# A change to a kernel

A Trainium2 kernel in Tile. Each change is traced through the code before it is run; then its result is given, and at the end why.

## The inputs

From the reference program:

~~~python
D_MODEL = 1024
BATCH = 1
SEQ = 512
DEPTH = 2
GRID_W = 64
CTX_LEN = 256
N_MIXERS = 2
N_RET_LAYERS = (DEPTH + 1) // 2
N_DIFF_LAYERS = DEPTH // 2
RET_HEADS = 4
RET_DK = D_MODEL // RET_HEADS
RET_DV = 2 * RET_DK
RET_CHUNK = 128
RET_IN = 2 * RET_HEADS * RET_DK + 3 * RET_HEADS * RET_DV
DIFF_HEADS = 8
DIFF_D = D_MODEL // (2 * DIFF_HEADS)
DIFF_Q_BLOCK = 128
FFN_HIDDEN = ((8 * D_MODEL // 3 + 127) // 128) * 128
CONV_W = 3
ROPE_BASE = 10000.0
EPS = 1e-6
kernel_name = "hybrid_retention_diffattn_dit"
_drawn_inputs = setup_inputs
def setup_inputs(seed: int = 0) -> dict:
    key = jax.random.key(seed)
    ks = jax.random.split(key, 24)
    f32 = jnp.float32
    nrm = lambda k, s, sc: jax.random.normal(k, s, f32) * sc
    base_logit = jnp.log(2.0 ** (5.0 + jnp.arange(RET_HEADS, dtype=f32)) - 1.0)
    return {
        "x": nrm(ks[0], (BATCH, SEQ, D_MODEL), 1.0),
        "c": nrm(ks[1], (BATCH, D_MODEL), 1.0),
        "ctx": nrm(ks[2], (BATCH, CTX_LEN, D_MODEL), 1.0),
        "c_ctx": nrm(ks[3], (D_MODEL,), 1.0),
        "ada_w": nrm(ks[4], (DEPTH, D_MODEL, 6 * D_MODEL), 0.5 * D_MODEL ** -0.5),
        "ada_b": nrm(ks[5], (DEPTH, 6 * D_MODEL), 0.02),
        "norm_g": 1.0 + nrm(ks[6], (DEPTH, 4, D_MODEL), 0.1),
        "ret_w_in": nrm(ks[7], (N_RET_LAYERS, D_MODEL, RET_IN), D_MODEL ** -0.5),
        "ret_w_out": nrm(ks[8], (N_RET_LAYERS, RET_HEADS * RET_DV, D_MODEL), (RET_HEADS * RET_DV) ** -0.5),
        "ret_decay_f": base_logit + nrm(ks[9], (N_RET_LAYERS, RET_HEADS), 0.05),
        "ret_decay_b": base_logit + nrm(ks[10], (N_RET_LAYERS, RET_HEADS), 0.05),
        "diff_w_in": nrm(ks[11], (N_DIFF_LAYERS, D_MODEL, 3 * D_MODEL), D_MODEL ** -0.5),
        "diff_w_out": nrm(ks[12], (N_DIFF_LAYERS, D_MODEL, D_MODEL), D_MODEL ** -0.5),
        "diff_lq1": nrm(ks[13], (N_DIFF_LAYERS, DIFF_D), 0.1),
        "diff_lk1": nrm(ks[14], (N_DIFF_LAYERS, DIFF_D), 0.1),
        "diff_lq2": nrm(ks[15], (N_DIFF_LAYERS, DIFF_D), 0.1),
        "diff_lk2": nrm(ks[16], (N_DIFF_LAYERS, DIFF_D), 0.1),
        "diff_subln": 1.0 + nrm(ks[17], (N_DIFF_LAYERS, 2 * DIFF_D), 0.1),
        "ffn_w_up": nrm(ks[18], (DEPTH, D_MODEL, 2 * FFN_HIDDEN), D_MODEL ** -0.5),
        "ffn_conv_w": nrm(ks[19], (DEPTH, CONV_W, FFN_HIDDEN), CONV_W ** -0.5),
        "ffn_conv_b": nrm(ks[20], (DEPTH, FFN_HIDDEN), 0.02),
        "ffn_w_down": nrm(ks[21], (DEPTH, FFN_HIDDEN, D_MODEL), FFN_HIDDEN ** -0.5),
    }
def setup_inputs(seed=0):
    import zlib
    import numpy as np
    out = dict(_drawn_inputs(seed))
    spreads = {}
    factors = {'diff_lq1': 4.972,
     'diff_lk1': 7.7,
     'diff_lq2': 4.893,
     'diff_lk2': 6.9,
     'ffn_conv_b': 7.842}
    for name, (base, spread) in spreads.items():
        noise = np.random.default_rng([zlib.crc32(name.encode()), seed]).standard_normal(out[name].shape)
        drawn = base * np.exp(spread * noise) if base else spread * noise
        out[name] = __import__('jax').numpy.asarray(drawn.astype(out[name].dtype))
    for name, factor in factors.items():
        out[name] = (out[name] * factor).astype(out[name].dtype)
    return out
~~~

## The kernel

This version passes the check below. Parts that the changes do not touch are left out, as marked.

~~~python
import math
from contextlib import ExitStack
import concourse.bass as bass
import concourse.tile as tile
from concourse import mybir
from concourse.masks import make_identity
from concourse._compat import with_exitstack
F32 = mybir.dt.float32
F32R = mybir.dt.float32r
BF16 = mybir.dt.bfloat16
AF = mybir.ActivationFunctionType
ALU = mybir.AluOpType
AX = mybir.AxisListType
PSUM = bass.MemoryType.PSUM
DRAM = bass.MemoryType.DRAM
P = 128
D = 1024
KT = 8
SEQ = 512
CTX = 256
NF = 22
EPS = 1e-6
AHEAD = 300
LAM_INIT = 0.8 - 0.6 * math.exp(-0.3)
@with_exitstack
def tile_hybrid_backbone(ctx: ExitStack, tc: tile.TileContext, A, out, dbg=None):
    nc = tc.nc
    ctx.enter_context(tc.manual_schedule(engines={mybir.EngineType.SP, mybir.EngineType.PE}))
    cst = ctx.enter_context(tc.tile_pool(name="cst", bufs=1))
    wp = ctx.enter_context(tc.tile_pool(name="wp", bufs=1))
    sp = ctx.enter_context(tc.tile_pool(name="sp", bufs=1))
    stp = ctx.enter_context(tc.tile_pool(name="stp", bufs=1))
    dr = ctx.enter_context(tc.tile_pool(name="dr", bufs=1, space=DRAM))
    def s2(dt=F32, shape=(P, 512), name="s2"):
        return sp.tile(list(shape), dt, tag="s2", name=name, bufs=31)
    def s6(dt=F32, shape=(P, 1536), name="s6"):
        return sp.tile(list(shape), dt, tag="s6", name=name, bufs=16)
    def t2(shape=(P, 512), dt=F32, name="t2"):
        return sp.tile(list(shape), dt, tag="t2", name=name, bufs=6)
# ... lines 40 to 46 left out
    def load_raw(src, big=False):
        raw = s6(name="wraw")[:, :1024] if big else wp.tile([P, 1024], F32, tag="wraw", name="wraw", bufs=3)
        nc.sync.dma_start(out=raw if len(src.shape) == 2 else raw.rearrange("p (a b) -> p a b", a=2), in_=src)
        return raw
    class W:
        def __init__(self, src, late=False, eng=None, big=False):
            raw = load_raw(src, big)
            with tc.high_priority(offset=AHEAD):
                self.make(raw, late, eng)
        def make(self, raw, late, eng):
            if late == "s6":
                self.n = 1024
                self.H, self.L = [s6(F32R, name="wlH")], [s6(F32R, name="wlL")]
                split(self.H[0][:, :1024], self.L[0][:, :1024], raw, eng)
            elif late:
                self.n = 512
                self.H = [s2(F32R, name="wlH") for _ in range(2)]
                self.L = [s2(F32R, name="wlL") for _ in range(2)]
                for i in range(2):
                    split(self.H[i], self.L[i], raw[:, i * 512 : i * 512 + 512], eng)
            else:
                self.n = 1024
                self.H = [wp.tile([P, 1024], F32R, tag="wH", name="wH", bufs=2)]
                self.L = [wp.tile([P, 1024], F32R, tag="wL", name="wL", bufs=2)]
                split(self.H[0], self.L[0], raw, eng)
        def __call__(self, c, n):
            i, o = divmod(c, self.n)
            return self.H[i][:, o : o + n], self.L[i][:, o : o + n]
    def mm3(ps, l, r, first, last):
        nc.tensor.matmul(ps, l[0], r[0], start=first, stop=False)
        nc.tensor.matmul(ps, l[0], r[1], start=False, stop=False)
        nc.tensor.matmul(ps, l[1], r[0], start=False, stop=last)
# ... lines 79 to 84 left out
    csil = cst.tile([P, KT, 2], F32, name="csil")
# ... lines 86 to 90 left out
    sel = cst.tile([4, 2], F32, name="sel")
    adab = cst.tile([P, 2, 6, KT], F32, name="adab")
    gn = cst.tile([P, 2, 4, KT], F32, name="gn")
    cw = cst.tile([P, 2, NF, 4], F32, name="cw")
# ... lines 95 to 112 left out
    h1d = dr.tile([768, D], F32, name="h1d")
# ... lines 114 to 135 left out
        if chunk in (1, 4):
            nc.vector.scalar_tensor_tensor(out=m, in0=m, scalar=1.0, in1=gn[:, layer, 0 if chunk == 1 else 2, :],
                                           op0=ALU.add, op1=ALU.mult)
        if chunk in (2, 5):
# ... lines 140 to 142 left out
        ps = psp.tile([P, 512], F32, tag="b", name="psg")
# ... lines 144 to 147 left out
    def load_gate(layer, chunk, v):
        i = layer * 4 + (0 if chunk == 2 else 2) + v
        g = [s2(name="G"), s2(name="G")]
        row = gd[i].rearrange("a b -> (a b)")
# ... lines 152 to 154 left out
    class UT:
# ... lines 156 to 161 left out
        def part(self, p, k):
            if p == "c" or isinstance(p, int) and p >= 4:
                a, n = (0, 256) if p == "c" else ((p - 4) * P, P)
                o = slice((k % 2) * 256 + a, (k % 2) * 256 + a + n)
                return self.slot(16 + k // 2)[:, o], self.slot(20 + k // 2)[:, o]
            o = slice(p * P, (p + 1) * P) if isinstance(p, int) else {
                "x": slice(0, 512), "g0": slice(0, 256), "g1": slice(256, 512)}[p]
            return self.slot(k)[:, o], self.slot(8 + k)[:, o]
# ... lines 170 to 182 left out
    def to_u(ps, n, k, u, p, layer, sub_i, v):
        H, L = u.part(p, k)
        uf = t2((P, n), name="uf")
        modulated(uf, ps, k, layer, sub_i, v)
        split(H, L, uf)
    def norm_pair(psp, u, p, xn, layer, sub_i, tag="b"):
# ... lines 189 to 197 left out
    def proj_tok(psp, u, units, toks, evac, first=None):
# ... lines 199 to 208 left out
    def feat(u, w, ps, p):
        for k in range(KT):
            mm3(ps, w(k * P, P), u.part(p, k), k == 0, k == KT - 1)
    def finish_a(ps, G, hp):
        r = rstd_of(ps[0], ps[1])
        tmp = []
        for i in range(2):
            tmp.append(t2(name="ft"))
            nc.vector.tensor_tensor(out=tmp[i], in0=ps[i], in1=G[i], op=ALU.mult)
        hn = [s2(name="hn"), s2(name="hn")]
        for i in range(2):
            nc.vector.scalar_tensor_tensor(out=hn[i], in0=tmp[i], scalar=r, in1=hp[i], op0=ALU.mult, op1=ALU.add)
# ... lines 221 to 224 left out
    class FFNUp:
        def __init__(self, psp, u, layer, withc, between):
            self.psp, self.u, self.layer, self.withc, self.between = psp, u, layer, withc, between
            self.hx, self.hc, self.w, self.ps = [], [], {}, {}
        def weights(self, f, gv, late):
            if (f, gv) not in self.w:
                self.w[f, gv] = W(A["up"][self.layer, 2 * f + gv], late)
            return self.w[f, gv]
        def run(self, f, gv, p, late=False):
            for _ in self.steps(f, gv, p, late):
                pass
        def steps(self, f, gv, p, late=False):
            w = self.weights(f, gv, late)
            key = (f, gv, "c" if p == "c" else "x")
            if key not in self.ps:
                self.ps[key] = self.psp.tile([P, 512], F32, tag="b", name="psf")
            o = {"x": slice(0, 512), "g0": slice(0, 256), "g1": slice(256, 512), "c": slice(0, 256)}[p]
            for k in range(KT):
                mm3(self.ps[key][:, o], w(k * P, P), self.u.part(p, k), k == 0, k == KT - 1)
                yield
        def conv(self, f, p):
            layer = self.layer
            if p == "x":
                if f % 3 == 0:
                    self.xt = s6(shape=(P, 3, 512), name="hTx")
                self.hx.append(self.xt[:, f % 3, :])
                dst, n = self.hx[f], 512
            else:
                if f % 2 == 0:
                    self.ct = s2(shape=(P, 2, 256), name="hTc")
                self.hc.append(self.ct[:, f % 2, :])
                dst, n = self.hc[f], 256
            g, v = self.ps.pop((f, 0, p)), self.ps.pop((f, 1, p))
            w0, w1, w2, cbias = (cw[:, layer, f, i : i + 1] for i in range(4))
            c = t2(name="conv")
            nc.scalar.activation(out=c[:, :n], in_=g[:, :n], func=AF.Identity, scale=w1, bias=cbias)
            nc.vector.scalar_tensor_tensor(out=c[:, 1:n], in0=g[:, : n - 1], scalar=w0, in1=c[:, 1:n],
                                           op0=ALU.mult, op1=ALU.add)
            nc.vector.scalar_tensor_tensor(out=c[:, : n - 1], in0=g[:, 1:n], scalar=w2, in1=c[:, : n - 1],
                                           op0=ALU.mult, op1=ALU.add)
            nc.scalar.activation(out=c[:, :n], in_=c[:, :n], func=AF.Silu)
            nc.vector.tensor_tensor(out=dst, in0=v[:, :n], in1=c[:, :n], op=ALU.mult)
        def rest(self, f0):
            parts = ("x", "c") if self.withc else ("x",)
            for f in range(f0, NF):
                for gv in range(2):
                    for p in parts:
                        self.run(f, gv, p)
                    self.between()
                for p in parts:
                    self.conv(f, p)
    def lhs_x(src):
        def at(k):
            x = src(k)
            H, L = s2(F32R, name="lxH"), s2(F32R, name="lxL")
            with tc.high_priority(offset=AHEAD):
                split(H, L, x)
            return lambda t: (H[:, t * P : (t + 1) * P], L[:, t * P : (t + 1) * P])
        return at
    def lhs_c(src):
        def at(k):
            x = src(k)
            HL = s2(F32R, (P, 2, 256), name="lcHL")
            with tc.high_priority(offset=AHEAD):
                split(HL[:, 0, :], HL[:, 1, :], x)
            return lambda t: (HL[:, 0, (t - 4) * P : (t - 3) * P], HL[:, 1, (t - 4) * P : (t - 3) * P])
        return at
    cbs = tc.tile_pool(name="cbs", bufs=1)
    cb = cbs.__enter__().tile([P, 2, 1024], F32, name="cb")
    l0 = tc.tile_pool(name="l0", bufs=1)
    l0p = l0.__enter__()
    psA = tc.tile_pool(name="psA", bufs=8, space=PSUM)
    psp = psA.__enter__()
    bank = lambda name, shape=(P, 512): psp.tile(list(shape), F32, tag="b", name=name)
# ... lines 299 to 320 stand in the diff
        nc.vector.tensor_scalar(out=adaF[:, 0, :, 1, k], in0=adaF[:, 0, :, 1, k], scalar1=1.0,
# ... lines 322 to 327 stand in the diff
        for i in range(2):
            nc.vector.tensor_scalar(out=hs[i], in0=hs[i], scalar1=r, scalar2=None, op0=ALU.mult)
    def xpose_x(k):
        ps = bank("pst")
        for t in range(4):
            nc.tensor.transpose(ps[:, t * P : (t + 1) * P], xs[t][k // 4][:, (k % 4) * P : (k % 4 + 1) * P], ident)
        return ps
    def warm(n):
        ps = bank("warm")
        for _ in range(n):
            nc.tensor.matmul(ps[:, :P], ones, ones, start=True, stop=True)
    warm(13)
    ada_w(0)
    xs = [load_h(tok_src(t)) for t in range(4)]
    for dst, src in ((sel, "sel"), (adab, "adab"), (gn, "gn")):
        nc.sync.dma_start(out=dst, in_=A[src])
# ... lines 344 to 377 stand in the diff
        scale_in(xs[t])
    gates = {}
    def silu_to(t, ps):
        gates[t] = s2(name="gate")
        nc.scalar.activation(out=gates[t], in_=ps, func=AF.Silu)
    for t in range(4):
        silu_to(t, gpx[t])
    def first_ctx():
        norm_pair(psp, U, "c", xs[4:6], 0, 0)
    def first_gate_ctx():
        for t in (4, 5):
            ps = bank("psa")
            for k in range(KT):
                mm3(ps, U.part(t, k), gw[k // 2]((k % 2) * 512, 512), k == 0, k == KT - 1)
            silu_to(t, ps)
    rcos = l0p.tile([P, 512], F32, name="rcos")
    rsin = l0p.tile([P, 512], F32, name="rsin")
    def constants():
        nc.sync.dma_start(out=cw, in_=A["cw"])
        nc.sync.dma_start(out=subg, in_=A["subln"])
        nc.scalar.activation(out=subg, in_=subg, func=AF.Copy, scale=1.0 - LAM_INIT)
        nc.sync.dma_start(out=rcos, in_=A["rope0"][0])
        nc.sync.dma_start(out=rsin, in_=A["rope0"][1])
        lq = t2((P, 256), name="lq")
        nc.sync.dma_start(out=lq, in_=A["lql"].rearrange("a b -> (a b)").partition_broadcast(P))
# ... lines 403 to 407 left out
        nc.vector.tensor_reduce(out=ls[:, 0:2], in_=lj[:, :128].rearrange("p (a b) -> p a b", a=2), axis=AX.X, op=ALU.add)
        nc.gpsimd.tensor_tensor(out=ls[:, 2:4], in0=etile[:, 0:2], in1=ls[:, 0:2], op=ALU.pow)
        nc.vector.tensor_tensor(out=ls[:, 4:5], in0=ls[:, 3:4], in1=ls[:, 2:3], op=ALU.subtract)
        nc.vector.tensor_scalar(out=nlam, in0=ls[:, 4:5], scalar1=-LAM_INIT, scalar2=None, op0=ALU.add)
        dec = st(name="dec")
        nc.sync.dma_start(out=dec, in_=A["decay"].partition_broadcast(P))
# ... lines 414 to 417 left out
        nc.vector.tensor_scalar(out=z2, in0=z, scalar1=2.0, scalar2=None, op0=ALU.add)
# ... lines 419 to 421 left out
        nc.vector.tensor_scalar(out=ac, in0=z2, scalar1=2.0 / 19, scalar2=2.0 / 17, op0=ALU.mult, op1=ALU.add)
        for n in range(15, 0, -2):
            nc.vector.tensor_tensor(out=ac, in0=ac, in1=z2, op=ALU.mult)
            nc.vector.tensor_scalar(out=ac, in0=ac, scalar1=2.0 / n, scalar2=None, op0=ALU.add)
        nc.vector.tensor_tensor(out=ac, in0=ac, in1=z, op=ALU.mult)
        nc.vector.scalar_tensor_tensor(out=ac, in0=nd, scalar=0.0, in1=ac, op0=ALU.max, op1=ALU.add)
        nc.vector.tensor_scalar(out=lg, in0=ac, scalar1=-1.0, scalar2=None, op0=ALU.mult)
        nc.sync.dma_start(out=cb, in_=A["cvec"].rearrange("a b -> (a b)").partition_broadcast(P))
        for v in range(2):
            nc.scalar.activation(out=cb[:, v, :], in_=cb[:, v, :], func=AF.Silu)
    ada_list = [(0, c, f, (0, 1)) for c in (2, 3, 4, 5) for f in range(KT)]
    ada_list += [(1, c, f, (0, 1) if c < 2 else (0,)) for c in range(6) for f in range(KT)]
    ada_at = [0]
    grows = []
    def ada_next(n=1):
        for _ in range(n):
            i = ada_at[0]
            if i >= len(ada_list):
                return
            ada_at[0] += 1
            layer, c, f, vecs = ada_list[i]
            ada_unit(cb, layer, c, f, vecs, i)
            if f == KT - 1:
                for v in vecs:
                    ada_finish(layer, c, v)
                    if c in (2, 5):
                        grows.append((layer, c, v))
# ... lines 449 to 451 left out
    def y_out(h, yg):
        for fp in range(2):
            ps = bank("psy", (P, 2, 256))
            for f in range(2):
                for t in range(2):
                    ff = 2 * fp + f
                    nc.tensor.transpose(ps[:, f, t * P : (t + 1) * P], yg[4 + t][:, ff * P : (ff + 1) * P], ident)
            o = t2((P, 2, 256), name="yo")
            nc.scalar.activation(out=o, in_=ps, func=AF.Copy)
            for f in range(2):
                nc.gpsimd.dma_start(out=yTd[h * 4 + 2 * fp + f, :, 512:768], in_=o[:, f, :])
        for f in range(4):
            ps = bank("psy")
            for t in range(4):
                nc.tensor.transpose(ps[:, t * P : (t + 1) * P], yg[t][:, f * P : (f + 1) * P], ident)
            o = t2(name="yo")
            nc.scalar.activation(out=o, in_=ps, func=AF.Copy)
            nc.gpsimd.dma_start(out=yTd[h * 4 + f, :, 0:512], in_=o)
    prev_y = None
    for h in range(4):
        w0 = h * 16
        qk = []
        for qi in range(2):
            px = [bank("psqx") for _ in range(2)]
            pc = bank("psqc", (P, 2, 256))
            for c in range(2):
# ... lines 478 to 486 left out
                if prev_y is not None and c == 0:
                    y_out(h - 1, prev_y)
                    prev_y = None
            hl = []
            for c in range(2):
# ... lines 492 to 495 left out
                H, L = s2(F32R, name="qxH"), s2(F32R, name="qxL")
# ... lines 497 to 506 left out
        for d in range(2):
            M = l0p.tile([P, 768], F32, tag=f"M{d}", name=f"M{d}")
            nc.sync.dma_start(out=M, in_=A["dtab"][d])
            nc.scalar.activation(out=M, in_=M, func=AF.Exp, scale=lg[:, 4 * d + h : 4 * d + h + 1])
# ... lines 511 to 516 left out
            Ms.append(M)
        if h > 0:
            gates = {}
            proj_tok(psp, U, [win[w0 + i] for i in range(4)], range(6), silu_to, gfirst)
# ... lines 521 to 523 left out
        if h == 0:
            gates = {}
            proj_tok(psp, U, [win[w0 + 12 + i] for i in range(4)], range(6), silu_to)
        pk = [[s6(F32R, name="PH"), s6(F32R, name="PL"), s6(F32R, name="PH"), s6(F32R, name="PL")] for _ in range(2)]
# ... lines 528 to 532 left out
        def put(d, key, ps, i0, n, m0):
            pi, o = offs[d][key]
            H, L = pk[d][2 * pi][:, o : o + n], pk[d][2 * pi + 1][:, o : o + n]
            tmp = t2(name="ptmp")
            nc.vector.scalar_tensor_tensor(out=tmp[:, :n], in0=ps[:, i0 : i0 + n], scalar=1.0 / 16.0,
                                           in1=Ms[d][:, m0 : m0 + n], op0=ALU.mult, op1=ALU.mult)
            split(H, L, tmp[:, :n])
            blk[d][key] = (H, L, i0)
        for j in range(6):
            ps = bank("pss")
            js = slice((j % 4) * P, (j % 4 + 1) * P)
            kk = [(kx[c][0][:, js], kx[c][1][:, js]) if j < 4 else (kcH[:, c, js], kcL[:, c, js]) for c in range(2)]
            for c in range(2):
                mm3(ps, kk[c], qx[c], c == 0, c == 1)
            if j < 4:
                put(0, ("x", j), ps, P * j, 512 - P * j, 0)
                put(1, ("x", j), ps, 0, P * j + P, 640 - P * j)
                continue
            c_ = j - 4
            psc = bank("pssc")
            for c in range(2):
                mm3(psc[:, :256], kk[c], (qcH[:, c, :], qcL[:, c, :]), c == 0, c == 1)
# ... lines 555 to 559 left out
        def split_v(t, ps):
            H, L = s2(F32R, name="vH"), s2(F32R, name="vL")
            nc.scalar.activation(out=H, in_=ps, func=AF.Copy)
            sub(L, ps, H.bitcast(F32))
            V[t] = (H, L)
        proj_tok(psp, U, [win[w0 + 8 + i] for i in range(4)], (4, 5, 0, 1, 2, 3), split_v)
        def retain(d, i, gate):
# ... lines 567 to 573 left out
            ps = bank("pso")
            for n, (key, j) in enumerate(terms):
                H, L, i0 = blk[d][key]
                o = ii * P - i0
                mm3(ps, (H[:, o : o + P], L[:, o : o + P]), V[j], n == 0, n == len(terms) - 1)
# ... lines 579 to 581 left out
            rsq(s[:, 1:2], s[:, 0:1], 512, 1)
            nc.vector.scalar_tensor_tensor(out=gate, in0=ps, scalar=s[:, 1:2], in1=gate, op0=ALU.mult, op1=ALU.mult)
        for i in (4, 5, 0, 1, 2, 3):
            retain(0, i, yg[i])
        if h > 0:
            gates = {}
            proj_tok(psp, U, [win[w0 + 12 + i] for i in range(4)], range(6), silu_to)
        for i in (4, 5, 3, 2, 1, 0):
            retain(1, i, gates[i])
            nc.vector.tensor_tensor(out=yg[i], in0=yg[i], in1=gates[i], op=ALU.add)
        prev_y = yg
    def load_y(src, lo, hi):
        def at(k):
            y = s2(name="yin")
            nc.sync.dma_start(out=y[:, : hi - lo], in_=src[k, :, lo:hi])
# ... lines 597 to 609 stand in the diff
                    if t == 3:
                        hook()
                    pss[t] = [bank("pso") for _ in range(2)]
                run(t, k, w, lt)
            if k >= nk - 6:
                hp.append(load_h(prev(len(hp))))
        last = [(k, W(unit(k), "s6" if k == nk - 1 else False), lx(k)) for k in (nk - 2, nk - 1)]
        Gc = load_gate(0, chunk, 1)
        wcs, lcs = [], {}
        def ahead(k):
            for j in range(min(k + 3, nk - 1) + 1):
                if j not in lcs:
                    lcs[j] = lc(j)
                if j == len(wcs) and j <= k + 2:
                    wcs.append(W(unit(j), j % 3 == 2 if seven else "s6" if j % 2 == 0 else False))
        ahead(0)
        for t in range(4):
            for k, w, lt in last:
                run(t, k, w, lt)
        u = Seven() if seven else UT()
        hs, xn = {}, {}
        def fin(t):
            hs[t] = finish_a(pss[t], G, hp[t])
        def sc(t):
            xn[t] = scaled(hs[t], t < 4)
        def tr(g):
            norm_pair(psp, u, f"g{g}", [xn[2 * g], xn[2 * g + 1]], layer, sub_i)
        fin(0)
        fin(1)
        def keep(t):
            store(dst_x(t), hs[t])
# ... lines 641 to 646 stand in the diff
            side[8] = lambda: tr(1)
        for t in (4, 5):
            pss[t] = [bank("pso") for _ in range(2)]
        first = None
        for k in range(nk):
            ahead(k)
            if k in side:
# ... lines 654 to 660 stand in the diff
        for t in (4, 5):
            hs[t] = finish_a(pss[t], Gc, hp[t])
        for t in (4, 5):
            sc(t)
        def ctx_part():
            if dst_c is not None:
                for t in (4, 5):
                    store(dst_c(t), hs[t])
            if seven:
                u.ctx_part(xn)
# ... lines 671 to 677 stand in the diff
        def tiles(self):
            if not self.H:
                for i in ORDER:
                    self.H[i], self.L[i] = s6(F32R, (P, 4, 384), name="tH"), s6(F32R, (P, 4, 384), name="tL")
        def sums(self, lo1, hi1, lo2, hi2, T, at):
            a, b, c, d = T
            stt = nc.vector.scalar_tensor_tensor
            sub(a, lo1, hi1)
# ... lines 686 to 692 stand in the diff
            uf = []
            for k in (q, q + 4):
                ps = bank("pst")
                for t in range(4):
                    nc.tensor.transpose(ps[:, t * P : (t + 1) * P], xn[t][k // 4][:, (k % 4) * P : (k % 4 + 1) * P], ident)
                uf.append(t2((P, 2, 2, P), name="uf"))
                modulated_on(uf[-1].rearrange("p a b c -> p (a b c)"), ps, k, 0, k < 4)
            v = [x[:, :, i, :] for x in uf for i in range(2)]
            T = [t2((P, 2, 2, P), name="T") for _ in range(2)]
            self.sums(*v, [x[:, i] for x in T for i in range(2)],
                      lambda o: o[:, q, :256].rearrange("p (a c) -> p a c", a=2))
        def ctx_part(self, xn):
            uf = [s6(shape=(P, 4, 256), name="ufc") for _ in range(2)]
            for q in range(4):
                ps = bank("pst", (P, 2, 256))
                for i in range(2):
                    k = q + 4 * i
                    for j in range(2):
                        nc.tensor.transpose(ps[:, i, j * P : (j + 1) * P],
                                            xn[4 + j][k // 4][:, (k % 4) * P : (k % 4 + 1) * P], ident)
                for i in range(2):
                    modulated_on(uf[i][:, q, :], ps[:, i, :], q + 4 * i, 1, i == 0)
            v = [x[:, :, i * P : (i + 1) * P] for x in uf for i in range(2)]
            T = [t2((P, 4, P), name="T") for _ in range(4)]
            self.sums(*v, T, lambda o: o[:, :, 256:384])
        def at(self, i, k, p):
            o = {"x": slice(0, 256), "c": slice(256, 384), "all": slice(0, 384)}[p]
            return self.H[i][:, k, o], self.L[i][:, k, o]
    def modulated_on(uf, ps, k, v, act):
        a, b = adaF[:, 0, v, 4, k : k + 1], adaF[:, 0, v, 3, k : k + 1]
        if act:
            nc.scalar.activation(out=uf, in_=ps, func=AF.Identity, scale=a, bias=b)
        else:
# ... lines 726 to 830 stand in the diff
        return [W(din[i], True) for i in (2, 3)]
    u, ctx_part, first = sublayer_out(
        NF, down, hx, lhs_c(load_y(hd, 512, 768)), 5, lambda t: rows(h1d, t),
        lambda t: rows(h2d, t), None, 1, 0, lambda: flush_rows(psp), pre_in, begun=begun)
    if dbg is not None:
        nc.gpsimd.dma_start(out=dbg["h1"], in_=h1d)
        nc.gpsimd.dma_start(out=dbg["h2"], in_=h2d)
    U = u
    lo, hi = slice(0, 64), slice(64, 128)
    cbs.__exit__(None, None, None)
    l1 = tc.tile_pool(name="l1", bufs=1, reuse_waits="tile")
    l1p = l1.__enter__()
    x2 = lambda name, shape=(P, 512): l1p.tile(list(shape), F32R, tag="x2", name=name, bufs=7)
    dcos = l1p.tile([P, 512], F32, name="dcos")
    dsin = l1p.tile([P, 512], F32, name="dsin")
    nc.gpsimd.dma_start(out=dcos, in_=A["rope1"][0])
    nc.gpsimd.dma_start(out=dsin, in_=A["rope1"][1])
    def rope(ps, eng=None, add=None):
        r, s = t2(name="dr"), t2(name="ds")
        nc.vector.stream_shuffle(s, ps, mask=[(i + 16) % 32 for i in range(32)])
        nc.vector.tensor_tensor(out=r, in0=ps, in1=dcos, op=ALU.mult)
        (eng or nc.vector).tensor_tensor(out=s, in0=s, in1=dsin, op=ALU.mult)
        (add or nc.vector).tensor_tensor(out=r, in0=r, in1=s, op=ALU.add)
# ... lines 854 to 856 left out
    def q_split(o, px, eng=None, add=None):
        q = rope(px, eng, add)
        o.q1, o.q2 = x2("q1"), x2("q2")
        for dst, h_, l_ in ((o.q1, lo, hi), (o.q2, hi, lo)):
            nc.scalar.activation(out=dst[h_, :], in_=q[h_, :], func=AF.Copy, scale=0.125)
            nc.vector.scalar_tensor_tensor(out=dst[l_, :], in0=q[h_, :], scalar=0.125, in1=dst[h_, :].bitcast(F32),
                                           op0=ALU.mult, op1=ALU.subtract)
    def k_split(o, px, eng=None, add=None):
        kr = rope(px, eng, add)
        o.k1, o.k2 = s2(F32R, name="k1"), s2(F32R, name="k2")
        o.l1, o.l2 = s2(F32R, name="kl1"), s2(F32R, name="kl2")
        for dst, ldst, a in ((o.k1, o.l1, lo), (o.k2, o.l2, hi)):
            for b in (lo, hi):
                nc.scalar.activation(out=dst[b, :], in_=kr[a, :], func=AF.Copy)
            for b in (lo, hi):
                sub(ldst[b, :], kr[a, :], dst[a, :].bitcast(F32))
    def kc_split(o, pc):
        o.kc, o.klc = s2(F32R, (P, 2, 256), name="kc"), x2("klc", (P, 2, 256))
        for i, a in ((0, lo), (1, hi)):
            for b in (lo, hi):
                nc.scalar.activation(out=o.kc[b, i, :], in_=pc[a, :256], func=AF.Copy)
        for i, a, b in ((0, lo, lo), (0, lo, hi), (1, hi, lo), (1, hi, hi)):
            sub(o.klc[b, i, :], pc[a, :256], o.kc[a, i, :].bitcast(F32))
    q0x, k0x = bank("psq"), bank("psk")
    qks = {0: QK()}
    feat(U, first[0], q0x, "x")
    q_split(qks[0], q0x)
    feat(U, first[1], k0x, "x")
    ctx_part()
    k_split(qks[0], k0x)
    v0 = [bank("psv", (P, 2, 256)) for _ in range(3)]
    wv = [W(din[i]) for i in range(2)]
    def v_tiles(ps, wv, tp):
        for k in range(KT):
            w = wv[k // 4]((k % 4) * 256, 256)
            for j in range(2):
                mm3(ps[:, j, :], U.part(2 * tp + j, k), w, k == 0 and j == 0, k == KT - 1 and j == 1)
                yield
    def v_split(ps):
        H, L = s2(F32R, (P, 2, 256), name="dvH"), s2(F32R, (P, 2, 256), name="dvL")
        nc.scalar.activation(out=H, in_=ps, func=AF.Copy)
        sub(L, ps, H.bitcast(F32))
        return H, L
    vs = {0: []}
    k0c = bank("pskc")
    for tp in range(2):
        for _ in v_tiles(v0[tp], wv, tp):
            pass
        vs[0].append(v_split(v0[tp]))
    feat(U, first[1], k0c[:, :256], "c")
    kc_split(qks[0], k0c)
    for _ in v_tiles(v0[2], wv, 2):
        pass
    vs[0].append(v_split(v0[2]))
    psA.__exit__(None, None, None)
    psB = tc.tile_pool(name="psB", bufs=1, space=PSUM, reuse_waits="tile")
    psp = psB.__enter__()
    NB = {"b": 2, "pt": 2, "po": 1, "s3": 1}
    class Banks:
        def tile(self, shape, dt, tag, name):
            return psp.tile(list(shape), dt, tag=tag, name=name, bufs=NB[tag])
    pb = Banks()
    bt = lambda tag, name, shape=(P, 512): pb.tile(shape, F32, tag, name)
# ... lines 920 to 929 left out
        ps = bt("b", "psq")
# ... lines 931 to 935 left out
        ps = bt("b", "psk")
# ... lines 937 to 939 left out
        ps = bt("b", "pskc")
# ... lines 941 to 968 left out
    up = lambda i: A["up"][1, i]
# ... lines 970 to 984 left out
    def part(outs, then=None):
        g = outs[0][0] // 2
        for kp in range(3):
            w = nextw()
            for kk in range(2):
                k = 2 * kp + kk
                while k >= 4 and k not in yT:
                    yield
                lt = lt_of(g, k)
                if k + 3 < 4:
                    lt_of(g, k + 3)
                if then is not None:
                    lt_of(then, k)
                if kp == 2:
                    continue
                for t, ps in outs:
                    mm3(ps, lt(t), w(kk * 512, 512), k == 0, k == 5)
                    yield
                    yield
        for t, ps in outs:
            for kk in range(2):
                mm3(ps, lt_of(g, 4 + kk)(t), w(kk * 512, 512), False, kk == 1)
                yield
                yield
    acc, acct = {}, {}
# ... lines 1010 to 1012 left out
        acc[t, n] = acct[t][:, n, :]
        with tc.high_priority(offset=20):
# ... lines 1015 to 1025 left out
        for hd in range(1, 8):
# ... lines 1027 to 1037 left out
        for tiles, n, then in (((0, 1), 0, None), ((0, 1), 1, 1), ((2, 3), 1, None)):
# ... lines 1039 to 1052 left out
        for i, _ in enumerate(part(outs)):
# ... lines 1054 to 1061 left out
        for t, ps in outs:
# ... lines 1063 to 1065 left out
        with tc.high_priority(offset=300):
# ... lines 1067 to 1071 left out
    held = [0]
    slot = [0]
    def fill(n):
        for _ in range(n):
# ... lines 1076 to 1080 left out
    class Head:
# ... lines 1082 to 1084 left out
        def scores(self, qt):
# ... lines 1086 to 1100 left out
            for a in range(2):
                acc = self.sums[:, qt : qt + 1] if a == 0 else nm[:, 2:3]
                nc.scalar.activation(out=E[:, a, :], in_=S[:, a * 768 : a * 768 + 768], func=AF.Exp,
                                     bias=nm[:, a : a + 1], accum_out=acc)
# ... lines 1105 to 1170 left out
    early = [(f, gv) for f in range(3) for gv in range(2)]
# ... lines 1172 to 1175 left out
        def tile(self, shape, dt, tag, name):
            i, self.n = self.n, self.n + 1
            if i < 3 or i >= 6 and i % 6 in (2, 3):
                j = i if i < 3 else i % 6 - 2
                if j == 0:
                    self.s3 = bt("s3", name, (P, 1536))
                return self.s3[:, j * 512 : (j + 1) * 512]
            return bt("po" if i == 3 else "b" if i % 6 in (4, 5) else "pt", name)
    F = FFNUp(Rotation(), u1, 1, False, lambda: None)
# ... lines 1185 to 1190 left out
    for s in range(32 + 4):
        slot[0] = s
        if s < 32:
            hd, qt = seq[s]
# ... lines 1195 to 1213 left out
        if 1 <= s <= 32:
            hd, qt = seq[s - 1]
            heads[hd].xpose(qt)
        fill(n2)
        if s % 2 == 1 and 3 <= s <= 33:
            hd, qt = seq[s - 2]
# ... lines 1220 to 1223 left out
    for _ in fl:
# ... lines 1225 to 1228 left out
        for _ in tile_end(t, w, pss):
# ... lines 1230 to 1249 left out
    lx = lhs_x(lambda k: F.hx[k])
# ... lines 1251 to 1274 left out
def _layout(inp):
# ... lines 1276 to 1320 left out
    cw = np.concatenate([a["ffn_conv_w"], a["ffn_conv_b"][:, None]], axis=1)
# ... lines 1322 to 1325 left out
    row, col = (t // 64).astype(f), (t % 64).astype(f)
# ... lines 1327 to 1356 left out
~~~

## The check

Each version is built for the chip and then run in the instruction-level simulator with its race detector on. The run must end, and the outputs must be finite and agree with the reference within bounds. A version can fail by a data race, a semaphore race, a deadlock, NaN or inf, wrong values, a read of memory that it has not written, or a refusal by the build. The simulator fills memory that was never written with NaN and refuses most reads of bytes that still belong to an earlier tile. Tile gives a tile its slot at its first write; tiles of one tag take their slots in the order in which the code first writes them, while other ready work may be reordered; a deadlock over slots is found when the kernel is built.

## Change 1, to the kernel above

~~~diff
--- before.py
+++ after.py
@@ -299,22 +299,29 @@
     U = UT()
     win = A["ret_in"]
     wada = {}
+    RAW = (0, 1)
     def ada_mm(k):
         ps = bank("psada")
+        n = 2 if k in RAW else 4
         for kh in range(2):
             w = wada.pop((k, kh))
             for q in range(4):
+                first, last = kh == 0 and q == 0, kh == 1 and q == 3
+                if k in RAW:
+                    nc.tensor.matmul(ps[:2, :256], csil[:, kh * 4 + q, :], w[:, q * 256 : q * 256 + 256], start=first, stop=last)
+                    continue
                 H, L = w(q * 256, 256)
                 c = cs[:, kh * 4 + q, :]
-                nc.tensor.matmul(ps[:4, :256], c, H, start=kh == 0 and q == 0, stop=False)
-                nc.tensor.matmul(ps[:4, :256], c, L, start=False, stop=kh == 1 and q == 3)
+                nc.tensor.matmul(ps[:4, :256], c, H, start=first, stop=False)
+                nc.tensor.matmul(ps[:4, :256], c, L, start=False, stop=last)
         row = t2((P, 256), name="adarow")
-        nc.scalar.activation(out=row[:4, :], in_=ps[:4, :256], func=AF.Copy)
+        nc.scalar.activation(out=row[:n, :], in_=ps[:n, :256], func=AF.Copy)
         return row
     def ada_fin(k, row):
         pf = bank("psadaf")
         for s in range(2):
-            nc.tensor.matmul(pf[:, 2 * s : 2 * s + 2], row[:4, s * P : (s + 1) * P], sel, start=True, stop=True)
+            n = 2 if k in RAW else 4
+            nc.tensor.matmul(pf[:, 2 * s : 2 * s + 2], row[:n, s * P : (s + 1) * P], sel[:n, :], start=True, stop=True)
         for s in range(2):
             nc.vector.tensor_scalar(out=adaF[:, 0, :, s, k], in0=pf[:, 2 * s : 2 * s + 2],
                                     scalar1=adab[:, 0, s, k : k + 1], scalar2=None, op0=ALU.add)
@@ -322,6 +329,9 @@
                                 scalar2=gn[:, 0, 0, k : k + 1], op0=ALU.add, op1=ALU.mult)
     def ada_w(k):
         for kh in range(2):
+            if k in RAW:
+                wada[k, kh] = load_raw(A["ada0"][k * 2 + kh], True)
+                continue
             wada[k, kh] = W(A["ada0"][k * 2 + kh], late=("s6" if kh == 0 else True) if k % 2 == 1 else False, eng=nc.gpsimd if 2 * k + kh in (5, 9, 13, 4, 6, 0) else None, big=True)
     def scale_in(hs):
         r = rstd_of(hs[0], hs[1])
@@ -344,34 +354,35 @@
     for t in range(4):
         scale_in(xs[t])
     rows_, gw = {}, {}
-    def u_of(k):
+    def u_of(k, between=lambda: None):
         ps = xpose_x(k)
+        between()
         ada_fin(k, rows_.pop(k))
         to_u(ps, 512, k, U, "x", 0, 0, 0)
     rows_[0] = ada_mm(0)
-    warm(6)
     ada_w(1)
     gw[0] = W(win[0], late=True)
+    warm(2)
     u_of(0)
-    warm(8)
+    ada_w(2)
     rows_[1] = ada_mm(1)
-    warm(4)
-    ada_w(2)
-    u_of(1)
-    warm(4)
-    rows_[2] = ada_mm(2)
     gpx = [bank("psa") for _ in range(4)]
+    def gate_x(k, t):
+        mm3(gpx[t], U.part(t, k), gw[k // 2]((k % 2) * 512, 512), k == 0, k == KT - 1)
     for k in range(KT):
         if k % 2 == 1 and k < 7:
             gw[k // 2 + 1] = W(win[k // 2 + 1], late=True)
         if k + 3 < KT:
             ada_w(k + 3)
+        if k + 1 < KT:
+            u_of(k + 1, lambda: (gate_x(k, 0), gate_x(k, 1)))
+        else:
+            gate_x(k, 0)
+            gate_x(k, 1)
+        gate_x(k, 2)
+        gate_x(k, 3)
         if k + 2 < KT:
-            u_of(k + 2)
-        if k + 3 < KT:
-            rows_[k + 3] = ada_mm(k + 3)
-        for t in range(4):
-            mm3(gpx[t], U.part(t, k), gw[k // 2]((k % 2) * 512, 512), k == 0, k == KT - 1)
+            rows_[k + 2] = ada_mm(k + 2)
     qw = [W(win[4])]
     xs += [load_h(tok_src(t)) for t in (4, 5)]
     for t in (4, 5):
@@ -597,13 +608,15 @@
             return y[:, : hi - lo]
         return at
     rows = lambda a, t: a[t * P : (t + 1) * P, :]
-    def sublayer_out(nk, unit, lx, lc, chunk, prev, dst_x, dst_c, layer, sub_i, hook, pre, seven=False, begun=()):
+    def sublayer_out(nk, unit, lx, lc, chunk, prev, dst_x, dst_c, layer, sub_i, hook, pre, seven=False, early=None, begun=()):
         G = load_gate(0, chunk, 0)
         pss, hp = {}, []
         def run(t, k, w, lt):
             for n in range(2):
                 mm3(pss[t][n], lt(t), w(n * 512, 512), k == 0, k == nk - 1)
         for k in range(nk - 2):
+            if seven:
+                ada_next(2)
             w, lt = begun[k] if k < len(begun) else (W(unit(k)), lx(k))
             for t in range(4):
                 if k == 0:
@@ -641,6 +654,7 @@
         side = {0: lambda: fin(2), 1: lambda: fin(3), 2: lambda: (keep(0), sc(0)), 3: lambda: (keep(1), sc(1)),
                 4: lambda: (keep(2), sc(2)), 5: lambda: (keep(3), sc(3))}
         if seven:
+            side[13] = early
             side |= {6 + 2 * q: lambda q=q: u.x_part(q, xn) for q in range(4)}
         else:
             side[5] = lambda: (keep(3), sc(3), tr(0))
@@ -654,7 +668,7 @@
                 side[k]()
             if k == nk - 2:
                 hp = {t: load_h(prev(t)) for t in (4, 5)}
-            if k == nk - 1:
+            if k == nk - (2 if seven else 1):
                 first = pre()
             for t in (4, 5):
                 run(t, k, wcs[k], lcs[k])
@@ -671,7 +685,7 @@
             else:
                 norm_pair(psp, u, "c", [xn[4], xn[5]], layer, sub_i)
         return u, ctx_part, first
-    ORDER = (1, 6, 5, 7, 2, 3, 4)
+    ORDER = (1, 6, 7, 5, 2, 4, 3)
     class Seven:
         def __init__(self):
             self.H, self.L = {}, {}
@@ -686,7 +700,7 @@
             sub(b, hi2, hi1)
             stt(out=c, in0=hi2, scalar=-1.0, in1=a, op0=ALU.mult, op1=ALU.subtract)
             stt(out=d, in0=c, scalar=-1.0, in1=lo2, op0=ALU.mult, op1=ALU.subtract)
-            for i, x in ((1, lo1), (6, c), (5, a), (7, b), (2, lo2), (3, hi2), (4, d)):
+            for i, x in ((1, lo1), (6, c), (7, b), (5, a), (2, lo2), (4, d), (3, hi2)):
                 split(at(self.H[i]), at(self.L[i]), x)
         def x_part(self, q, xn):
             self.tiles()
@@ -726,105 +740,116 @@
             nc.vector.tensor_scalar(out=uf, in0=ps, scalar1=a, scalar2=b, op0=ALU.mult, op1=ALU.add)
     hd = dr.tile([NF, P, 768], F32, name="hd")
     nop = [0]
-    def seven_w(f):
+    def seven_load(f):
         up = A["up"][0]
-        g = load_raw(up[2 * f])
-        sa, sb = s6(name="sa")[:, :1024], s6(name="sb")[:, :1024]
+        sa = s6(name="sa")[:, :1024]
         v2 = s2(name="v2")
         nc.sync.dma_start(out=sa.rearrange("p (u c) -> p u c", u=2),
                           in_=up[2 * f : 2 * f + 2, :, :512].rearrange("u p c -> p u c"))
-        nc.sync.dma_start(out=sb, in_=up[2 * f])
+        g = load_raw(up[2 * f])
         nc.sync.dma_start(out=v2, in_=up[2 * f + 1, :, 512:])
         with tc.high_priority(offset=AHEAD):
-            acc = lambda o, x: nc.gpsimd.dma_start(out=o, in_=x, accum_op=ALU.add)
-            acc(sa, up[2 * f + 1])
-            acc(sb[:, 512:], up[2 * f, :, :512])
-            for i in range(2):
-                acc(sb[:, i * 512 : i * 512 + 512], sa[:, 512:])
-            ops = {}
+            nc.gpsimd.dma_start(out=sa, in_=up[2 * f + 1], accum_op=ALU.add)
+        return g, sa, v2
+    def seven_w(loaded):
+        g, sa, v2 = loaded
+        with tc.high_priority(offset=AHEAD):
             H, L = wp.tile([P, 1024], F32R, tag="wH", name="wH", bufs=2), wp.tile([P, 1024], F32R, tag="wL", name="wL", bufs=2)
             split(H, L, g)
-            ops[1], ops[2] = (H[:, :512], L[:, :512]), (H[:, 512:], L[:, 512:])
-            for i, x in ((6, sb[:, :512]), (5, sa[:, 512:]), (7, sa[:, :512]), (3, sb[:, 512:]), (4, v2)):
+            ops = {1: (H[:, :512], L[:, :512]), 2: (H[:, 512:], L[:, 512:])}
+            sb = [s2(name="sb") for _ in range(2)]
+            nc.vector.tensor_tensor(out=sb[0], in0=g[:, :512], in1=sa[:, 512:], op=ALU.add)
+            for i, x in ((6, sb[0]), (7, sa[:, :512]), (5, sa[:, 512:]), (4, v2), (3, sb[1])):
+                if i == 3:
+                    nc.vector.tensor_tensor(out=sb[1], in0=g[:, 512:], in1=sb[0], op=ALU.add)
                 H, L = s2(F32R, name="opH"), s2(F32R, name="opL")
                 split(H, L, x)
                 ops[i] = H, L
         return ops
-    def ffn0(u, ops, ctx_part, then):
-        pool = tc.tile_pool(name="ff", bufs=1)
-        fp = pool.__enter__()
+    def seven_pass(f, u, ops, p, fp, after):
+        o, n = {"x": (0, 256), "c": (256, 128), "all": (0, 384)}[p]
+        o = slice(o, o + n)
         wide = lambda name: fp.tile([P, 3, 2, P], F32, tag=name, name=name)
-        for f in range(NF):
-            banks = {}
-            nxt = []
-            def product(i, p):
-                if i not in banks:
-                    banks[i] = bank("psf")
-                o = {"x": slice(0, 256), "c": slice(256, 384), "all": slice(0, 384)}[p]
-                H, L = ops[i]
-                for k in range(4):
-                    s = slice(k * P, k * P + P)
-                    mm3(banks[i][:, o], (H[:, s], L[:, s]), u.at(i, k, p), k == 0 and p != "c", k == 3 and p != "x")
-            def three(x):
-                return x[:, :384].rearrange("p (a c) -> p a c", a=3)
-            tmp = lambda name: s2(shape=(P, 384), name=name)
-            if f == 0:
-                for i in ORDER[:4]:
-                    product(i, "x")
-                ctx_part()
-                for i in ORDER[:4]:
-                    product(i, "c")
-            for i in ORDER:
-                if f > 0 or i in ORDER[4:]:
-                    product(i, "all")
-                ps = banks[i][:, :384]
-                add = lambda o, a, b: nc.vector.tensor_tensor(out=o, in0=a, in1=b, op=ALU.add)
-                if i == 1:
-                    nxt.append(seven_w(f + 1) if f + 1 < NF else then())
-                    p1 = tmp("p1")
-                    nc.scalar.activation(out=p1, in_=ps, func=AF.Copy)
-                elif i == 6:
-                    u2 = tmp("u2")
-                    add(u2, ps, p1)
-                elif i == 5:
-                    p5, u4 = tmp("p5"), tmp("u4")
-                    nc.scalar.activation(out=p5, in_=ps, func=AF.Copy)
-                    add(u4, u2, p5)
-                elif i == 7:
-                    u3, v = tmp("u3"), wide("val")
-                    add(u3, ps, u2)
-                    add(v[:, :, 1, :], three(u3), three(p5))
-                elif i == 2:
-                    g = wide("gate3")
-                    add(g[:, :, 0, :], three(ps), three(p1))
-                elif i == 3:
-                    add(g[:, :, 1, :], three(ps), three(u4))
-                else:
-                    add(v[:, :, 0, :], three(ps), three(u3))
-            flat = lambda x: x.rearrange("p a b c -> p (a b c)")
-            g, v = flat(g), flat(v)
-            c = flat(wide("conv3"))
-            w0, w1, w2, cbias = (cw[:, 0, f, i : i + 1] for i in range(4))
-            nc.scalar.activation(out=c, in_=g, func=AF.Identity, scale=w1, bias=cbias)
-            for a, b in ((0, 512), (512, 768)):
+        part = lambda x: x[:, {"x": slice(0, 2), "c": slice(2, 3), "all": slice(0, 3)}[p]]
+        tmp = lambda name: s2(shape=(P, n), name=name)
+        three = lambda x: x.rearrange("p (a c) -> p a c", c=P)
+        add = lambda o, a, b: nc.vector.tensor_tensor(out=o, in0=a, in1=b, op=ALU.add)
+        banks = {}
+        for i in ORDER:
+            on = {2: 1, 3: 5, 4: 7}.get(i)
+            banks[i] = banks[on] if on else bank("psf")[:, o]
+            ps = banks[i]
+            H, L = ops[i]
+            for k in range(4):
+                l, r = (H[:, k * P : k * P + P], L[:, k * P : k * P + P]), u.at(i, k, p)
+                for j, (a, b) in enumerate(((l[0], r[0]), (l[0], r[1]), (l[1], r[0]))):
+                    nc.tensor.matmul(ps, a, b, start=on is None and k == 0 and j == 0, stop=k == 3 and j == 2,
+                                     skip_group_check=on is not None)
+            if i == 1:
+                after()
+                p1 = tmp("p1")
+                nc.scalar.activation(out=p1, in_=ps, func=AF.Copy)
+            elif i == 6:
+                u2 = tmp("u2")
+                add(u2, ps, p1)
+            elif i == 7:
+                u3 = tmp("u3")
+                add(u3, ps, u2)
+            elif i == 5:
+                v = wide("val")
+                add(part(v)[:, :, 1, :], three(ps), three(u3))
+            elif i == 2:
+                g = wide("gate3")
+                nc.scalar.activation(out=part(g)[:, :, 0, :], in_=three(ps), func=AF.Copy)
+            elif i == 4:
+                add(part(v)[:, :, 0, :], three(ps), three(u2))
+            else:
+                add(part(g)[:, :, 1, :], three(ps), three(u2))
+        flat = lambda x: x.rearrange("p a b c -> p (a b c)")
+        g, v, c = flat(g), flat(v), flat(wide("conv3"))
+        w0, w1, w2, cbias = (cw[:, 0, f, i : i + 1] for i in range(4))
+        s = {"x": slice(0, 512), "c": slice(512, 768), "all": slice(0, 768)}[p]
+        nc.scalar.activation(out=c[:, s], in_=g[:, s], func=AF.Identity, scale=w1, bias=cbias)
+        for a, b in ((0, 512), (512, 768)):
+            if s.start <= a and b <= s.stop:
                 nc.vector.scalar_tensor_tensor(out=c[:, a + 1 : b], in0=g[:, a : b - 1], scalar=w0, in1=c[:, a + 1 : b],
                                                op0=ALU.mult, op1=ALU.add)
                 nc.vector.scalar_tensor_tensor(out=c[:, a : b - 1], in0=g[:, a + 1 : b], scalar=w2, in1=c[:, a : b - 1],
                                                op0=ALU.mult, op1=ALU.add)
-            nc.scalar.activation(out=c, in_=c, func=AF.Silu)
-            nc.vector.scalar_tensor_tensor(out=v, in0=v, scalar=-1.0, in1=c, op0=ALU.mult, op1=ALU.mult)
-            nc.gpsimd.dma_start(out=hd[f], in_=v)
-            ada_next(1)
-            ops = nxt[0]
+        nc.scalar.activation(out=c[:, s], in_=c[:, s], func=AF.Silu)
+        nc.vector.scalar_tensor_tensor(out=c[:, s], in0=v[:, s], scalar=-1.0, in1=c[:, s], op0=ALU.mult, op1=ALU.mult)
+        nc.gpsimd.dma_start(out=hd[f, :, s], in_=c[:, s])
+    def ffn0(u, loads, ops, ctx_part, then):
+        pool = tc.tile_pool(name="ff", bufs=1)
+        fp = pool.__enter__()
+        end = []
+        def more(f):
+            if f < NF:
+                loads.append(seven_load(f))
+        def prepare(f):
+            if f < NF:
+                ops.append(seven_w(loads[f]))
+            else:
+                end.extend(then())
+        seven_pass(0, u, ops[0], "x", fp, lambda: prepare(1))
+        seven_pass(1, u, ops[1], "x", fp, lambda: more(2))
+        ctx_part()
+        seven_pass(0, u, ops[0], "c", fp, lambda: None)
+        seven_pass(1, u, ops[1], "c", fp, lambda: (prepare(2), more(3)))
+        for f in range(2, NF):
+            seven_pass(f, u, ops[f], "all", fp, lambda: (prepare(f + 1), more(f + 2)))
         pool.__exit__(None, None, None)
-        return ops
+        return end
+    hd = dr.tile([NF, P, 768], F32, name="hd")
+    loads = []
     u, ctx_part, first = sublayer_out(
         16, lambda k: A["ret_out"][k], lhs_x(load_y(yTd, 0, 512)), lhs_c(load_y(yTd, 512, 768)), 2, tok_src,
-        lambda t: rows(h1d, t), lambda t: rows(h1d, t), 0, 1, lambda: y_out(3, prev_y), lambda: seven_w(0), True)
+        lambda t: rows(h1d, t), lambda t: rows(h1d, t), 0, 1, lambda: y_out(3, prev_y), lambda: seven_w(loads[0]), True,
+        lambda: loads.extend(seven_load(f) for f in range(2)))
     flush_rows(psp)
     l0.__exit__(None, None, None)
     down, hx = lambda k: A["down"][0, k], lhs_x(load_y(hd, 0, 512))
-    begun = ffn0(u, first, ctx_part, lambda: [(W(down(0)), hx(0)), (W(down(1), True), hx(1))])
+    begun = ffn0(u, loads, [first], ctx_part, lambda: [(W(down(0)), hx(0)), (W(down(1), True), hx(1))])
     ada_next(len(ada_list))
     din = A["diff_in"]
     def pre_in():
~~~

### Trace

1. Hunks in order.
 - `ada_mm`/`ada_fin`/`ada_w`: for k in `RAW = (0, 1)`, plain fp32 weights from `load_raw(..., True)` (tag s6) are multiplied by `csil`, with 2 output rows and `sel[:2, :]`.
 - First loop: `u_of`, `gate_x` and `ada_mm` are interleaved differently (PSUM tag b, `gpx`, `rows_`, `gw`).
 - `sublayer_out`: new `early` hook at `side[13]`, `ada_next(2)` per k, and `pre()` at nk-2 when `seven`.
 - `ORDER` and the split order in `sums` change.
 - `seven_w` is divided into `seven_load` (tags s6 `sa`, s2 `v2`, wraw `g`) and `seven_w` (tags wH, wL, s2).
 - `ffn0` becomes `seven_pass` over "x", "c" and "all", with products 2, 3, 4 accumulated onto the banks of 1, 5, 7.
 - `hd` is created a second time. The call to `sublayer_out` gets the loads list.

2. RAW path. For k=0, `w = wada.pop((0, kh))` is an fp32 [128,1024] view. The matmul takes `csil[:, kh*4+q, :]` [128,2] and `w[:, q*256 : q*256+256]`, giving ps[:2,:256]. All operands are fp32 in SBUF. Start is at kh=0,q=0 and stop at kh=1,q=3. `row[:2]` is written and `row[:2]` is read. Do the first two rows of `sel` form an identity? The values of `sel` and the filling of `cs` are in left-out lines; a high-then-low layout makes it so, and nothing printed contradicts that.

3. First loop, by trips. Before it: `rows_[0]`, U part 0, `rows_[1]`, with `ada_w(0..2)` done. k=0: `ada_w(3)`, transpose 1, `gate_x(0,0)` and `gate_x(0,1)` on `gw[0]`, `ada_fin(1)`, then `rows_[2]`. k=3: `gw[2]` is loaded, `gate_x(3,·)` uses `gw[1]` from k=1, `u_of(4)` pops `rows_[4]` made at k=2. k=5: `gw[3]`, `rows_[7]`. k=6: `u_of(7)` pops `rows_[7]`. k=7: the else branch. Banks: four `gpx` plus pst, psadaf and psada is 7 of 8. The lambda reads k within its own trip. Every name has its writer first.

4. The algebra of the shared banks. Product 2 adds onto bank 1 with start False, so `gate3[...,0]` is p1+p2, as before. Product 4 on bank 7 plus u2 is p4+(p7+u2)=p4+u3. Product 3 on bank 5 plus u2 is p3+u4. `val[...,1]` is p5+u3. The Trainium skill's PSUM page states that a matmul without `first_mm` adds where the bit is set; the bits of these columns were set by the same bank's first product, over the same columns. `sb[0]` = g low + sa high, and `sb[1]` = g high + sb[0], equal to the old DMA sums. The values agree.

5. `val`, `gate3` and `conv3`, one buffer each. A "c" pass writes `part(v)` = index 2:3 and then reads only slice(512,768), so no unwritten half is read. In the "x" pass only slice(0,512) is touched. The `hd` rows of f=0 and f=1 are stored in two pieces that together cover 0..768.

6. Slots of tag s6, 16 in all. `Seven.tiles` creates `self.H[i], self.L[i]` for 7 indices: 14 slots, read through `u.at` by every pass to the last f. Two slots remain. `side[13]` calls `seven_load(0)` and `seven_load(1)`: sa0, sa1, total 16. At k=14, `seven_w(loads[0])` holds the last reads of sa0, so sa0 frees. `prepare(1)` in pass(0,"x") reads sa1 last, so sa1 frees. Up to there the count works.

7. Next s6 writers in code order. `seven_pass(1, u, ops[1], "x", fp, lambda: more(2))` calls `seven_load(2)`: sa2 takes one of the two. Then `ctx_part()` runs `u.ctx_part(xn)`, whose `uf = [s6(shape=(P, 4, 256), name="ufc") for _ in range(2)]` needs two slots at once: both are filled over q=0..3 and only then read in `self.sums`. 14 + sa2 + 2 = 17 against 16. Does sa2 free before the second ufc is written?

8. The readers of sa2 are in `seven_w(loads[2])`, reached only from `seven_pass(1, u, ops[1], "c", fp, lambda: (prepare(2), more(3)))`, which stands after `ctx_part()` and after pass(0,"c"). Could the scheduler pull these reads ahead, helped by `high_priority`? They are `tensor_tensor(out=sb[0], ... in1=sa[:, 512:])` and the splits of both sa halves, all into s2 tiles. Tiles of one tag are first written in code order. Before these s2 tiles come the `tmp("p1")`, `tmp("u2")`, `tmp("u3")` of pass(0,"c"), also tag s2. Writing that u2 needs product 6 over `u.at(6, k, "c")`, columns 256:384, written only by the `sums` of `ctx_part` from its operand `c`, which needs both ufc tiles.

9. So the chain closes: second ufc waits for the slot of sa2; sa2's release waits for `seven_w(2)`'s reads; those wait, by tag order, for u2 of pass(0,"c"); u2 waits for `sums`; `sums` waits for the second ufc. Can a Seven tile free instead? No, all 14 are read by the later "c" and "all" passes. Can sa2 be first written after the ufc tiles? No, its DMA stands earlier in code. The old code called `ctx_part` at f=0 before `seven_w(1)`, when its own sa and sb were already read, so two slots were open.

10. Remaining places: the second `hd` tile replaces one never written, under the same name, and the readers use the later one. `loads` reaches index 0 at k=13, before `pre()` at k=14. The `wH` pair gives the same cycle no relief, since ops[0] and ops[1] both live through the "c" passes.

11. Weighing: the RAW rows of `sel` rest on left-out lines, which is a possible concern only. The s6 count of 17 against 16 holds on every schedule, with a closed wait among tiles, found when slots are assigned at the build. Forecast: a deadlock over slots.

Verdict before the run: it deadlocks (chance of passing: 6 in 100).

### Result

The version deadlocked.

~~~text
DeadlockException: Deadlock detected!
Tile wH_7818 (needed by I-7820, InstActivation from kernel.py::45) is waiting for a slot of tag 'wH' (without tag= or offset=, a tile's tag is its name) of pool 'wp' (bufs=2); all of that tag's slots are held by wH_7275, wH_7406.
Tile ufc_7647 (needed by I-7654, InstTensorScalarPtr from kernel.py::740) is waiting for a slot of tag 's6' of pool 'sp' (bufs=16); all of that tag's slots are held by sa_7541, tH_6927, tH_6929, tH_6931, tH_6933, tH_6935, tH_6937, tH_6939, tL_6928, tL_6930, tL_6932, tL_6934, tL_6936, tL_6938, tL_6940, ufc_7646.
If the tiles on a line above must be live at the same time, raise bufs= for their tag or give some of them another tag.
  line 1378, in kernel: with tile.TileContext(nc, schedule_with_timeline_sim=True) as tc:
~~~

## Trying a fix

Steps 7 to 9 found this. Of the 16 `s6` slots, 14 are `tH`/`tL`, `sa_7541` is `sa2` and `ufc_7646` is the first `ufc`; `ufc_7647` waits. `wH_7818` is `ops[2]`, behind `ops[0]` and `ops[1]`. `more(2)` must follow `ctx_part()`.

~~~diff
--- before.py
+++ after.py
@@ -833,7 +833,7 @@
                 end.extend(then())
         seven_pass(0, u, ops[0], "x", fp, lambda: prepare(1))
-        seven_pass(1, u, ops[1], "x", fp, lambda: more(2))
+        seven_pass(1, u, ops[1], "x", fp, lambda: None)
         ctx_part()
-        seven_pass(0, u, ops[0], "c", fp, lambda: None)
+        seven_pass(0, u, ops[0], "c", fp, lambda: more(2))
         seven_pass(1, u, ops[1], "c", fp, lambda: (prepare(2), more(3)))
         for f in range(2, NF):
~~~

Both `ufc` tiles now take the two slots beside the 14 of `Seven`, and free them after `sums`; `sa2` and `sa3` follow, again 16 at most. The `wH` wait ends once the pass over `ops[0]` and "c" is done. The move takes no added slot: `v2` of f=2 starts later, when `xn` is read. Left-out lines, the `sel` rows and a second fault hidden behind the deadlock remain as risks. Chance of passing: 84 in 100.

The patched version passed the check.

The run bears out that the cycle over `s6` is gone; the patched version was not run on a chip. The patch cures the fault and keeps the rest of the change. It gives up the chance for the `sa` load of f=2 to overlap the "x" pass of f=1 and `ctx_part()`. "`more(2)` must follow `ctx_part()`" is too strong: the message also names more `bufs` or another tag as a way out; whether the memory has room for a further `s6` tile is not shown. No other printed place needs mending.

## Why change 1 failed

The deciding rule comes from Tile: slots of one tag are given in the order of first writes and come back after the holding tile's last use, here a read. When only two slots are open, a load placed before a call that needs both takes one of them until its last reader has run. Here that reader also has to wait for the output of `ctx_part()`, through the order of the `s2` tiles, so neither can go on. In the earlier kernel `ctx_part()` ran at f=0 before `seven_w(1)`, when no staged tile of the next block was held, so two slots beside those of `Seven` were open.

On a chip. The build stops while the instructions are being ordered, so no program exists and nothing reaches a chip.

The trace in hindsight. The forecast was right. Steps 6 to 9 decided it, and they hold. Step 9 closes the cycle through `s2` order, which the message does not print; that leg follows from the printed code. The `wH` line, which step 10 touched only in passing, was a consequence: it went away with the cycle, and the patched version changes nothing about `wH`. Step 2 rested on left-out lines for `sel`; the patched version keeps the RAW path and its values agree with the reference in the check, so that doubt is settled for the simulator. Step 10's reading of the second `hd` is borne out too, since the patched version keeps both lines and passes.

To carry over. When a load is moved ahead of a call that needs several tiles of the same tag, count the tag's live tiles at that call, and check whether the reader that frees the early load itself depends on that call's output, be it through its data or through the slot order of another tag.
